# A change to a kernel

A Trainium2 kernel in raw Bass. Each change is traced through the code before it is run; then its result is given, and at the end why.

## The inputs

From the reference program:

~~~python
D_MODEL = 1024
BATCH = 1
SEQ = 512
DEPTH = 2
N_MIXERS = 4
DN_ALPHA = (2.0 * DEPTH) ** 0.25
DN_BETA = (8.0 * DEPTH) ** -0.25
LN_EPS = 1e-5
GDN_HEADS = 8
GDN_DK = D_MODEL // GDN_HEADS
GDN_DV = D_MODEL // GDN_HEADS
GDN_CONV = 4
GDN_CHUNK = 64
RET_HEADS = 4
RET_DK = D_MODEL // RET_HEADS
RET_DV = 2 * D_MODEL // RET_HEADS
RET_CHUNK = 128
RET_ROPE_BASE = 10000.0
GMLP_CHUNK = 128
GMLP_WIDTH = 2 * D_MODEL
GMLP_GROUPS = 8
SB_HEADS = 16
SB_DH = D_MODEL // SB_HEADS
SB_BLOCK = 128
FFN_HIDDEN = ((8 * D_MODEL // 3 + 255) // 256) * 256
FFN_CONV = 3
F32 = jnp.float32
DEPTH_2 = 1
HG_HEADS = 4
HG_HD = 128
HG_WIDTH = HG_HEADS * HG_HD
HG_CHUNK = 64
NSA_HEADS = 8
NSA_KV_HEADS = 2
NSA_HD = 64
NSA_GROUP = NSA_HEADS // NSA_KV_HEADS
NSA_WIDTH = NSA_HEADS * NSA_HD
NSA_KV_WIDTH = NSA_KV_HEADS * NSA_HD
N_BRANCH = 3
CMP_BLOCK = 32
CMP_STRIDE = 16
CMP_HIDDEN = 256
SLC_BLOCK = 64
SLC_TOPK = 16
SLC_Q_CHUNK = 64
WIN = 512
WIN_Q_BLOCK = 128
ROPE_DIM = NSA_HD // 4
def setup_inputs(seed=0):
    out = dict(first_inputs(seed))
    for name, value in second_inputs(seed + 1).items():
        if name != "x":
            out[name + "_2"] = value
    return out
def setup_inputs(seed=0):
    import zlib
    import numpy as np
    out = dict(_drawn_inputs(seed))
    spreads = {}
    factors = {'cond_b': 8.0,
     'ada_b': 4.429,
     'ffn_conv_b': 8.0,
     'gdn_norm_w': 8.0,
     'norm1_g_2': 6.833,
     'hg_norm_g_2': 22.073,
     'q_norm_g_2': 93.804,
     'k_norm_g_2': 30.593,
     'pe_cmp_2': 200.0,
     'norm2_g_2': 20.198,
     'conv_b_2': 20.775}
    for name, (base, spread) in spreads.items():
        noise = np.random.default_rng([zlib.crc32(name.encode()), seed]).standard_normal(out[name].shape)
        drawn = base * np.exp(spread * noise) if base else spread * noise
        out[name] = __import__('jax').numpy.asarray(drawn.astype(out[name].dtype))
    for name, factor in factors.items():
        out[name] = (out[name] * factor).astype(out[name].dtype)
    return out
~~~

## The kernel

This version passes the check below. Parts that the changes do not touch are left out, as marked.

~~~python
from contextlib import ExitStack
import numpy as np
import concourse.bass as bass
from concourse import mybir
ACT = mybir.ActivationFunctionType
ALU = mybir.AluOpType
F32 = mybir.dt.float32
I32 = mybir.dt.int32
AX = mybir.AxisListType.X
P = 128
D = 1024
T = 512
KC = D // P
# ... lines 14 to 19 left out
FC = FF // P
GH = 8
# ... lines 22 to 35 left out
        self.n, self.plan, self.engine = 0, plan, engine
    def tick(self, *name):
        self.n += 1
        if name:
            self.plan[(self.engine, *name)] = self.n
        return 1
    def mark(self, *name):
        self.plan[(self.engine, *name)] = self.n
# ... lines 44 to 74 left out
def program(nc, dr, out, plan):
    loads = load_order()
    load_at = {key: n for n, key in enumerate(loads)}
    with ExitStack() as ctx:
        def sb(name, shape, dt=F32):
            return ctx.enter_context(nc.sbuf_tensor(name, shape, dt))
        def sem(name):
            return ctx.enter_context(nc.semaphore(name))
        B = [ctx.enter_context(nc.psum_tensor(f"bank{i}", [P, 512], F32)) for i in range(8)]
        B4 = [b[:, :].rearrange("p (i c) -> p i c", c=P) for b in B]
        pe_done, act_done, dve_done, pool_done = (sem(n) for n in ("pe_done", "act_done", "dve_done", "pool_done"))
# ... lines 86 to 101 left out
        PE, AC, DV, PO = (Steps(plan, e) for e in ("pe", "act", "dve", "pool"))
        DONE = {"pe": pe_done, "act": act_done, "dve": dve_done, "pool": pool_done}
        def at(*name):
            return plan.get(name, 1)
        ring = sb("ring", [P, SLOTS, SLOT])
        XT = sb("XT", [P, KC, T])
        HT = sb("HT", [P, KC, T])
# ... lines 109 to 113 left out
        ones = sb("ones", [P, 4, P])
        sel = sb("sel", [P, GH, P])
# ... lines 116 to 118 left out
        lnp = sb("lnp", [P, 6, KC, 2])
        ffc = sb("ffc", [P, 3, FC, 2, 4])
        gconv = sb("gconv", [P, 3 * GH, 4])
        gvec = sb("gvec", [P, 16])
        cvec = sb("cvec", [P, 3, KC])
        evec = sb("evec", [P, 2, KC])
        wab = sb("wab", [P, KC, 64])
# ... lines 126 to 131 stand in the diff
            if len(shape) == 2:
                v = v.rearrange("p (a b) -> p a b", b=shape[1])
            if len(shape) == 3:
                v = v.rearrange("p (a b c) -> p a b c", b=shape[1], c=shape[2])
            return v
# ... lines 137 to 140 left out
        def begin(eng, me, stage):
            n = stages.index(stage) if stage in stages else (stages.append(stage) or len(stages) - 1)
            if n and eng is not None:
                for other, steps in (("pe", PE), ("act", AC), ("dve", DV), ("pool", PO)):
                    v = plan.get((other, "end", stages[n - 1]), 0)
                    if v:
                        eng.wait_ge(DONE[other], v)
# ... lines 148 to 172 left out
        def pe_ada_sums(pe, i, b):
            for g in range(4):
                pe.wait_ge(dve_done, at("dve", "ada", i, 4 * b + g))
                acc = acc_of(i, 4 * b + g).rearrange("p u c -> p (u c)")
                last = nc.tensor.matmul(ada_bank(b)[32 * g:32 * g + 32, :], ones[:, 0, 0:32], acc, start=True, stop=True)
            last.then_inc(pe_done, PE.tick("ada_sums", i, b))
        def act_ada_rows(act, i, b):
            act.wait_ge(pe_done, at("pe", "ada_sums", i, b))
            nc.scalar.activation(ada_rows(b), ada_bank(b)[:, :], ACT.Copy).then_inc(act_done, AC.tick("ada_rows", i, b))
        def pe_ada_columns(pe, i, b):
            pe.wait_ge(act_done, at("act", "ada_rows", i, b))
            for u in range(4):
                last = nc.tensor.transpose(ada_turned(i, b)[:, u, :], ada_rows(b)[:, u * P:(u + 1) * P], ident[:, :])
            last.then_inc(pe_done, PE.tick("ada_columns", i, b))
        def dve_ada_columns(dve, i, b):
            dve.wait_ge(pe_done, at("pe", "ada_columns", i, b))
            for g in range(4):
                c = 16 * b + 4 * g
                nc.vector.tensor_tensor(mod[:, i, c:c + 4], ada_turned(i, b)[:, :, 32 * g], ada_b[:, i, c:c + 4], ALU.add).then_inc(dve_done, DV.tick())
            dve.wait_ge(dve_done, DV.n)
            c = 16 * b
            nc.vector.tensor_scalar(mod1[:, i, c:c + 16], mod[:, i, c:c + 16], 1.0, None, ALU.add).then_inc(dve_done, DV.tick("mod", i, c + 16))
# ... lines 195 to 205 left out
        before, bias1 = small[:, 56:64], small[:, 48:56]
# ... lines 207 to 264 left out
        def dve_first(dve):
# ... lines 266 to 274 left out
            def modulated(n):
# ... lines 276 to 278 left out
            for m, l in enumerate(FIRST):
# ... lines 280 to 283 left out
                nc.vector.reduce_sum(total, B4[FIRST_BANK[m]][:, :, 0::32], AX).then_inc(dve_done, DV.tick())
# ... lines 285 to 295 left out
        def dve_ada(dve, i, l, k0=0, k1=KC):
            n = load_at[("ada", i, l)]
            e = int(i == 2)
            if k0 == 0:
                dve.wait_ge(ring_full[n % SLOTS], landed(n))
                if i and l >= LATE:
                    dve.wait_ge(pe_done, at("pe", "ada_columns", i, (l - LATE) // 4))
                elif i == 1 and l < 2:
                    dve.wait_ge(pe_done, at("pe", "ada", 0, 10 + l))
                elif i == 2:
                    dve.wait_ge(pe_done, at("pe", "ada_columns", 1, 2))
# ... lines 307 to 310 left out
            acc = acc_of(i, l)
            for k in range(k0, k1):
                if k == 0:
                    ins = nc.vector.tensor_scalar(acc, w[:, :, 0, :], evec[:, e, 0:1], None, ALU.mult)
                else:
                    dve.wait_ge(dve_done, ada_step[0])
                    ins = nc.vector.scalar_tensor_tensor(out=acc, in0=w[:, :, k, :], scalar=evec[:, e, k:k + 1], in1=acc,
# ... lines 318 to 322 left out
        squares = [region(19456 + n * T, T) for n in range(2)]
# ... lines 324 to 329 stand in the diff
        def out_weights(pe, tag, n, k):
# ... lines 331 to 333 left out
        def out_steps(pe, tag, n, bank, src, k0, k1, first, last):
            for k in range(k0, k1):
                ins = nc.tensor.matmul(B[bank][:, :], out_weights(pe, tag, n, k), src(k), start=(first and k == k0), stop=(last and k == k1 - 1))
# ... lines 337 to 357 left out
        def dve_ahead(dve, tag, i, n, bank):
            g = mod1 if i < 2 else mod
            dve.wait_ge(pe_done, at("pe", tag, "ahead", n))
            dve.wait_ge(pool_done, at("pool", "gdn", "scaled", KC - 1))
            nc.vector.scalar_tensor_tensor(out=XT[:, n, :], in0=B[bank][:, :], scalar=g[:, i, 16 + n:17 + n], in1=XT[:, n, :],
                                           op0=ALU.mult, op1=ALU.add).then_inc(dve_done, DV.tick(tag, "ahead", n))
        def pe_gdn_out(pe):
# ... lines 365 to 369 left out
            for m, n in enumerate(OUT_ORDER):
                bank = GDN_BANK[n]
# ... lines 372 to 395 left out
        def pe_mix_proj(pe, c, n):
# ... lines 397 to 405 left out
            bank = B[6 * c + n % 2]
# ... lines 407 to 419 left out
        def act_mix_out(act):
            tag, norm, keep = "mix_out", "norm5", up_hooks(act, 2)
            begin(act, "act", tag)
            def square(c, n):
# ... lines 424 to 465 left out
        def dve_mix_out(dve):
            tag, norm = "mix_out", "norm5"
            begin(dve, "dve", tag)
            first, second = dve_weights(dve, 2, 0)
# ... lines 470 to 477 left out
            def normed(c, n):
# ... lines 479 to 504 left out
        def pe_sums(pe, tag, last_chunk, has_mean, has_squares=True):
# ... lines 506 to 514 left out
            if has_squares:
                pe.wait_ge(act_done, at("act", tag, "square", KC - 1))
                nc.tensor.matmul(B[3][:, :], ones[:, 1, :], squares[(KC - 1) % 2], start=False, stop=True)\
                    .then_inc(pe_done, PE.tick(tag, "sums", KC - 1))
            PE.mark("end", tag)
        def act_residual(act, tag, order):
            begin(act, "act", tag)
            for m, n in enumerate(order):
# ... lines 523 to 525 left out
                nc.scalar.activation(squares[m % 2], XT[:, n, :], ACT.Square).then_inc(act_done, AC.tick(tag, "square", m))
            AC.mark("end", tag)
# ... lines 528 to 541 stand in the diff
            pe.wait_ge(act_done, at("act", norm, "modulated" if norm == "norm4" else "left", k))
        def up_bank(j):
# ... lines 544 to 548 left out
        def pe_up(pe, i):
            tag, norm = f"up{i}", ("norm0", "norm2", "norm5")[i]
            begin(None, None, tag)
            def product(j, name, out_, w, x, first, inputs=None):
                for k in range(4):
                    if inputs is not None:
                        wait_input(pe, norm, inputs + k)
# ... lines 556 to 616 left out
        def pe_down(pe, i, has_mean, has_squares=True):
# ... lines 618 to 626 left out
            for p in range(KC // 2):
# ... lines 628 to 660 left out
                    m4()
                pe.wait_ge(dve_done, at("dve", tag, "t", p))
# ... lines 663 to 671 stand in the diff
            def square(m):
                act.wait_ge(dve_done, at("dve", tag, "res", ORDER[m]))
                if m >= 2:
                    act.wait_ge(dve_done, at("dve", tag, "sq_sum", max(m - 2, 1)))
                nc.scalar.activation(squares[m % 2], XT[:, ORDER[m], :], ACT.Square).then_inc(act_done, AC.tick(tag, "square", m))
            for p in range(KC // 2):
# ... lines 678 to 685 left out
                nc.scalar.activation(up_m1[0], B[p % 2][:, 0:TH], ACT.Copy).then_inc(act_done, AC.tick(tag, "m1", p))
                act.wait_ge(pe_done, at("pe", tag, "M7", p))
                nc.scalar.activation(up_m7, B[4 + p % 2][:, 0:TH], ACT.Copy).then_inc(act_done, AC.tick(tag, "m7", p))
# ... lines 689 to 692 left out
        def down_weights(dve, i, p):
# ... lines 694 to 708 left out
            def second():
# ... lines 710 to 720 left out
            return first, second, third, sum_1, sum_3
        def dve_down(dve, i, gate, mi, has_mean, has_squares=True):
# ... lines 723 to 728 stand in the diff
                if half == 2:
                    x = x.rearrange("p (a t) -> p a t", a=2)
                ins = nc.vector.scalar_tensor_tensor(out=x, in0=src, scalar=g[:, mi, gate + n:gate + n + 1], in1=x, op0=ALU.mult, op1=ALU.add)
                ins.then_inc(dve_done, DV.tick(tag, *name) if name else DV.tick())
            def taken(n):
                m = n_sum[0]
                n_sum[0] += 1
                if has_mean and 0 < m < KC - 1:
                    dve.wait_ge(dve_done, DV.n)
                    nc.vector.tensor_tensor(x_sum, XT[:, ORDER[0], :] if m == 1 else x_sum, XT[:, n, :], ALU.add)\
                        .then_inc(dve_done, DV.tick(tag, "x_sum", m))
            for p in range(KC // 2):
                Bg, Bx, a, b = B[p % 2], B[4 + p % 2], 2 * p, 2 * p + 1
                if p:
# ... lines 743 to 749 stand in the diff
                    dve.wait_ge(pool_done, at("pool", ("norm0", "norm2")[i], "affine"))
                add(a, 0, Bg[:, 0:TH], g, ("c11", p))
# ... lines 752 to 771 left out
                add(b, 2, up_U2.rearrange("p (a t) -> p a t", a=1).to_broadcast([P, 2, TH]), g, ("res", b))
                add(a, 1, up_U2, g)
# ... lines 774 to 783 stand in the diff
        ffn_u = region(FC * T + 2 * T, 2, T)
        up_T = [region(13312 + 1024 * n, 4, TH) for n in range(4)]
# ... lines 786 to 790 left out
        ORDER = (1, 0, 3, 2, 5, 4, 7, 6)
# ... lines 792 to 812 left out
        def dve_square_sum(dve, tag, n):
            if 0 < n < KC - 1:
                dve.wait_ge(act_done, at("act", tag, "square", n))
                if n > 1:
# ... lines 817 to 822 stand in the diff
                dve_modulation(dve, g, b, i, sc, sh)
            if scaled is not None:
                nc.vector.tensor_scalar(comb_v[:, 2, :], g, ALPHA if scaled else 1.0, None, ALU.mult).then_inc(dve_done, DV.tick())
                nc.vector.tensor_scalar(comb_v[:, 3, :], b, ALPHA if scaled else 1.0, None, ALU.mult).then_inc(dve_done, DV.tick())
        def dve_modulation(dve, g, b, i, sc, sh):
            m1 = mod1[:, i, sc:sc + KC]
            nc.vector.tensor_tensor(comb_v[:, 0, :], g, m1, ALU.mult).then_inc(dve_done, DV.tick())
            nc.vector.tensor_tensor(comb_v[:, 1, :], b, m1, ALU.mult).then_inc(dve_done, DV.tick())
            dve.wait_ge(dve_done, DV.n)
            nc.vector.tensor_tensor(comb_v[:, 1, :], comb_v[:, 1, :], mod[:, i, sh:sh + KC], ALU.add).then_inc(dve_done, DV.tick())
# ... lines 833 to 841 stand in the diff
                dve.wait_ge(dve_done, DV.n)
                nc.vector.tensor_scalar(rstd[:, cols], rstd[:, cols], 0.0, None, ALU.max).then_inc(dve_done, DV.tick(tag, "var", c))
            parts = [(0, n, n + 1) for n in range(4)] + [(0, 4, 6), (0, 6, 8)] + [(1, n, n + 2) for n in range(0, KC, 2)]
            def wide(v, part):
                c, n0, n1 = part
                return v[:, HALVES[c]].rearrange("p (a t) -> p a t", a=1).to_broadcast([P, n1 - n0, TH])
            def centre(part):
                c, n0, n1 = part
                x = XT[:, n0:n1, HALVES[c]]
                nc.vector.tensor_tensor(x, x, wide(B[2], part), ALU.subtract).then_inc(dve_done, DV.tick(tag, "centred", c, n0))
            centre(parts[0])
            centre(parts[1])
            for m, part in enumerate(parts):
                c, n0, n1 = part
                x = XT[:, n0:n1, HALVES[c]]
                if n0 == 0:
                    dve.wait_ge(act_done, at("act", tag, "rstd", c))
                dve.wait_ge(dve_done, at("dve", tag, "centred", c, n0))
                nc.vector.tensor_tensor(x, x, wide(rstd, part), ALU.mult).then_inc(dve_done, DV.tick(tag, "normed", c, n0))
                if n1 == n0 + 2:
                    DV.mark(tag, "normed", c, n0 + 1)
# ... lines 863 to 884 stand in the diff
            nc.scalar.activation(out_, src, ACT.Ln, bias=gvec[:, eps:eps + 1]).then_inc(act_done, AC.tick())
            act.wait_ge(act_done, AC.n)
            return nc.scalar.activation(out_, out_, ACT.Exp, scale=-0.5)
        def act_layer_norm(act, tag, stats, hooks):
            begin(None, None, tag)
            act_root_tables()
            act.wait_ge(pe_done, at("pe", stats, "sums", KC - 1))
            for c, cols in enumerate(HALVES):
                nc.scalar.activation(mean2[:, cols], B[2][:, cols], ACT.Square).then_inc(act_done, AC.tick(tag, "mean2", c))
            for c, cols in enumerate(HALVES):
                act.wait_ge(dve_done, at("dve", tag, "var", c))
                act_rsqrt(act, rstd[:, cols], rstd[:, cols], 4).then_inc(act_done, AC.tick(tag, "rstd", c))
            for c, cols in enumerate(HALVES):
                for n in range(KC):
                    act.wait_ge(dve_done, at("dve", tag, "normed", c, n))
                    nc.scalar.activation(HT[:, n, cols], XT[:, n, cols], ACT.Identity, bias=comb_v[:, 1, n:n + 1], scale=comb_v[:, 0, n:n + 1])\
                        .then_inc(act_done, AC.tick(tag, READY[c], n))
# ... lines 902 to 923 stand in the diff
                pool.wait_ge(act_done, at("act", tag, after, n))
                nc.gpsimd.tensor_scalar(XT[:, n, :], XT[:, n, :], comb_v[:, 2, n:n + 1], comb_v[:, 3, n:n + 1], ALU.mult, ALU.add)\
# ... lines 926 to 951 stand in the diff
                dve.wait_ge(dve_done, DV.n)
# ... lines 953 to 957 left out
        def dve_weights(dve, i, j):
# ... lines 959 to 970 left out
            def second():
# ... lines 972 to 991 left out
        def dve_up(dve, i):
            tag, norm = f"up{i}", ("norm0", "norm2", "norm5")[i]
# ... lines 994 to 1026 left out
            def ada(j, half):
                first_blocks = {1: (0, 0, 2), 2: (0, 2, 5), 3: (0, 5, 8), 7: (1, 0, 4), 8: (1, 4, 8)}
                step = 2 * j + half - 1
# ... lines 1030 to 1035 left out
            for j in range(FC + 1):
                if j < FC:
                    Bg, Bx = up_bank(j), B[2 + j % 2]
                    first, second = dve_weights(dve, i, min(j + 1, FC - 1))
# ... lines 1040 to 1406 left out
        def act_gdn(act):
# ... lines 1408 to 1485 left out
            def square(h, u):
# ... lines 1487 to 1625 left out
        def dve_gdn(dve):
# ... lines 1627 to 1715 left out
            def normed(h):
# ... lines 1717 to 1851 left out
        def pool_gdn(pool):
# ... lines 1853 to 1913 left out
            def scaled(n):
# ... lines 1915 to 2050 left out
        def act_ret_out(act):
            begin(None, None, "ret_out")
            def square(m):
# ... lines 2054 to 2176 left out
        def pe_ret(pe):
            begin(None, None, "ret")
            def mean(h):
# ... lines 2180 to 2264 left out
            for h in range(RH):
                X = 4 - 4 * (h % 2)
# ... lines 2267 to 2293 left out
        def dve_ret(dve):
# ... lines 2295 to 2335 left out
            def rope(h, parts=(0, 2)):
                X = 4 - 4 * (h % 2)
# ... lines 2338 to 2348 left out
            def centred(h):
                X = 4 - 4 * (h % 2)
# ... lines 2351 to 2360 left out
            def scaled(h):
# ... lines 2362 to 2384 left out
            for h in range(RH):
                X = 4 - 4 * (h % 2)
# ... lines 2387 to 2466 left out
        def act_ret(act):
# ... lines 2468 to 2484 left out
            for h in range(RH):
                X, Y = 4 - 4 * (h % 2), 4 * (h % 2)
# ... lines 2487 to 2491 left out
                for a in range(2):
                    act.wait_ge(pe_done, at("pe", "ret", "M2", "v", h, a))
                    nc.scalar.activation(ret_V[:, a, 0:TH], B[Y + a][:, 0:TH], ACT.Copy).then_inc(act_done, AC.tick("ret", "v", h, a))
# ... lines 2495 to 2502 left out
                for c in range(4):
                    act.wait_ge(pe_done, at("pe", "ret", "o", h, c))
                    nc.scalar.activation(OT_r[:, 4 * h + c, :], B[X + c][:, :], ACT.Copy).then_inc(act_done, AC.tick("ret", "o", h, c))
# ... lines 2506 to 2529 left out
        angle = [region(21504 + n * T, T) for n in range(4)]
# ... lines 2531 to 2552 stand in the diff
                    w = slot_of(pe, key).rearrange("p (k n) -> p k n", k=KC)
                    last = nc.tensor.matmul(bank[:, :], HT[:, k, x * P:(x + 1) * P], w[:, k, :], start=(k == 0), stop=(k == KC - 1))
                elif kind == "v":
                    w = slot_of(pe, key)[:, 0:KC * 280].rearrange("p (k n) -> p k n", k=KC)
                    last = nc.tensor.matmul(bank[:, 0:280], HT[:, k, x * P:(x + 1) * P], w[:, k, :], start=(k == 0), stop=(k == KC - 1))
                else:
                    w = units(pe, key)
                    u = x if kind == "c" else "qfgn".index(kind)
                    last = nc.tensor.matmul(bank[:, :], w[:, u, k, :], HT[:, k, :], start=(k == 0), stop=(k == KC - 1))
                if k == KC - 1:
                    last.then_inc(pe_done, PE.tick("mix", "unit", c))
                    if kind == "n" or (kind in "icv" and x == 3):
                        used(key)
            steps[0] = max(steps[0], n)
# ... lines 2567 to 2573 stand in the diff
                    ins = nc.scalar.activation(KH[:, x, :], bank[:, :], ACT.Sigmoid, scale=-1.0)
                elif kind in "qg":
                    ins = nc.scalar.activation((QH if kind == "q" else GH_)[:, x, :], bank[:, :], ACT.Silu)
                elif kind == "v":
                    ins = nc.scalar.activation(VSW[:, x, :], bank[:, 0:280], ACT.Copy)
# ... lines 2579 to 2581 left out
                ins.then_inc(act_done, AC.tick("mix", "unit", c))
            units_out[0] = max(units_out[0], n)
        def act_logf(act, h):
            act_root_tables()
            act.wait_ge(dve_done, at("dve", "mix", "f", h))
            nc.scalar.activation(BH[:, h, :], BH[:, h, :], ACT.Ln).then_inc(act_done, AC.tick("mix", "logf", h))
# ... lines 2588 to 2592 left out
        def dve_f(dve, h):
            e0, e1 = small[:, 4:8], small[:, 8:12]
            dve.wait_ge(act_done, at("act", "mix", "unit", UNITS.index(("f", h))))
            nc.vector.tensor_scalar(BH[:, h, :], BH[:, h, :], e1[:, h:h + 1], e0[:, h:h + 1], ALU.mult, ALU.add)
            nc.vector.tensor_scalar(KH[:, h, :], KH[:, h, :], e1[:, h:h + 1], None, ALU.mult).then_inc(dve_done, DV.tick("mix", "f", h))
        def dve_scan(dve, h):
            dve.wait_ge(act_done, at("act", "mix", "logf", h))
            dve.wait_ge(dve_done, DV.n)
            nc.vector.tensor_tensor_scan(NXT_B[:, h, :], hreset, BH[:, h, :], 0.0, ALU.mult, ALU.add).then_inc(dve_done, DV.tick("mix", "scan", h))
        def dve_angles(dve, n):
            if n == 0:
                dve.wait_ge(nsa_tables_in, 16)
            else:
                dve.wait_ge(dve_done, at("dve", "mix", "angle", n - 1))
# ... lines 2607 to 2627 left out
        def dve_mix_front(dve):
            def step(ins):
# ... lines 2630 to 2659 left out
        def pe_hg(pe):
# ... lines 2661 to 2663 left out
            for h in range(HH):
                for t, (kind, x) in enumerate(TASKS):
                    if kind == "diag":
                        pe.wait_ge(pool_done, at("pool", "hg", "k", h, t))
# ... lines 2668 to 2673 left out
                    elif kind == "level":
                        pe.wait_ge(pool_done, at("pool", "hg", "k", h, t))
                        pe.wait_ge(dve_done, at("dve", "hg", "q", h, t))
                        ql, kl = tiles(hgb["QL"]), tiles(hgb["KL"])
                        for i in range(NT):
                            last = nc.tensor.matmul(B4[1 + x % 2][:, i, :], kl[:, i, :], ql[:, i, :], start=True, stop=True)
# ... lines 2680 to 2685 stand in the diff
                    if kind != "qe":
                        pe_fill(pe, steps, fill_to(h, FILL_SLOT[t]))
                pe.wait_ge(act_done, at("act", "hg", "kd", h))
                if h == 0:
                    pe.wait_ge(act_done, at("act", "mix", "unit", UNITS.index(("i", 3))))
# ... lines 2691 to 2706 left out
                nc.tensor.matmul(B[5][:, :], ones[:, 3, :], hgb["AT"], start=True, stop=True).then_inc(pe_done, PE.tick("hg", "oss", h))
# ... lines 2708 to 3107 left out
        def dve_nsa(dve):
            begin(dve, "dve", "nsa")
            def step(ins):
# ... lines 3111 to 3148 left out
            def scaled(n):
# ... lines 3150 to 3178 left out
            def normed(n):
# ... lines 3180 to 3200 left out
            for n, (r, parts) in enumerate(ITEMS):
# ... lines 3202 to 3212 left out
                if r and n == FIRST_OF[r] + 1:
                    dve.wait_ge(pe_done, at("pe", "nsa", "pv", LAST_OF[r - 1]))
                    nc.vector.tensor_copy(HT[half(0), 3 + r, :], B[4][half(0), :]).then_inc(dve_done, DV.tick("nsa", "o", r - 1))
# ... lines 3216 to 3218 left out
            nc.vector.tensor_copy(HT[half(0), 7, HALVES[1]], B[4][half(0), HALVES[1]]).then_inc(dve_done, DV.tick("nsa", "o", 3))
            DV.mark("end", "nsa")
        def pool_nsa(pool):
# ... lines 3222 to 3225 left out
            ins.then_inc(pool_done, PO.tick("nsa", "zeros"))
# ... lines 3227 to 3235 left out
        def _(pe):
# ... lines 3237 to 3247 left out
            begin(None, None, "norm2"); PE.mark("end", "norm2")
            pe_up(pe, 1)
# ... lines 3250 to 3257 stand in the diff
            begin(None, None, "norm5")
            pe_up(pe, 2)
            pe_down(pe, 2, False, False)
        @block.sync
        def _(sp):
# ... lines 3263 to 3269 left out
            for n in issued:
# ... lines 3271 to 3274 left out
                if n == SLOTS:
# ... lines 3276 to 3279 left out
                    for c in range(KC // 2):
                        sp.dma_start(XT[:, 2 * c:2 * c + 2, :], dr["xT"][:, 2 * c:2 * c + 2, :]).then_inc(x_in[c], 16)
# ... lines 3282 to 3310 left out
        def _(act):
# ... lines 3312 to 3320 left out
            act_ret(act)
            act_ret_out(act)
# ... lines 3323 to 3330 stand in the diff
            act_nsa(act)
            act_mix_out(act)
            act_up(act, 2)
            act_down(act, 2, False)
            for n in ORDER:
                act.wait_ge(dve_done, at("dve", "down2", "res", n))
                act.dma_start(out[:, n, :], XT[:, n, :]).then_inc(stored, 16)
            act.wait_ge(stored, 16 * KC)
        @block.vector
        def _(dve):
# ... lines 3341 to 3348 left out
            dve_layer_norm(dve, "norm0", "gdn_out", 0, 0, 32, 24, True)
            dve_up(dve, 0)
            dve_down(dve, 0, 40, 0, True)
            dve_layer_norm(dve, "norm1", "down0", 1, 1, 8, 0, True)
            dve_ret(dve)
            dve_ret_out(dve)
# ... lines 3355 to 3362 stand in the diff
            dve_up(dve, 2)
            dve_down(dve, 2, 40, 2, False, False)
        @block.gpsimd
        def _(pool):
            PO.mark("end", "cond")
# ... lines 3368 to 3370 left out
            pool_layer_norm(pool, "norm0")
            PO.mark("end", "up0")
            PO.mark("end", "down0")
            pool_layer_norm(pool, "norm1")
            pool_ret(pool)
            PO.mark("end", "ret_out")
# ... lines 3377 to 3383 stand in the diff
            for s in ("mix_out", "norm5", "up2", "down2"):
                PO.mark("end", s)
# ... lines 3386 to 3520 left out
~~~

## The check

Each version is built for the chip and then run in the instruction-level simulator with its race detector on. The run must end, and the outputs must be finite and agree with the reference within bounds. A version can fail by a data race, a semaphore race, a deadlock, NaN or inf, wrong values, a read of memory that it has not written, or a refusal by the build. The simulator fills memory that was never written with NaN and refuses most reads of bytes that still belong to an earlier tile.

## Change 1, to the kernel above

~~~diff
--- before.py
+++ after.py
@@ -126,6 +126,8 @@
         small = sb("small", [P, 64])
         rqk = sb("rqk", [P, 16])
         comb_v = sb("comb_v", [P, 4, KC])
+        weigh = sb("weigh", [P, 4, KC])
+        weigh_sums = sb("weigh_sums", [P, 4])
         def region(offset, *shape):
             size = int(np.prod(shape))
             v = arena[:, offset:offset + size]
@@ -324,6 +326,10 @@
         rstd = region(18944, T)
         mean2 = region(18432, T)
         x_sum, sq_sum = mean2, rstd
+        SECOND = "down1"
+        G_ONE, G_TWO, G_SQ = 3, 1, 0
+        sum_gx, sum_bx, sum_gq = region(17536, T), sel[:, 0:4, :].rearrange("p i c -> p (i c)"), region(12800, T)
+        second, second_b, mean = region(0, T), region(T, T), region(2 * T, T)
         OUT_ORDER = (4, 0, 5, 1, 2, 6, 3, 7)
         GDN_BANK = {4: 0, 5: 1, 0: 4, 1: 5, 2: 6, 6: 0, 3: 4, 7: 1}
         AHEAD_OUT = 4
@@ -528,14 +534,15 @@
         def pe_keep_clock(pe, n):
             for _ in range(n):
                 nc.tensor.matmul(B[6][:, 0:P], ident[:, :], ident[:, :], start=True, stop=True)
-        def pe_squares(pe, tag):
-            for n in range(KC):
-                pe.wait_ge(act_done, at("act", "norm3", "square", n))
-                nc.tensor.matmul(B[3][:, :], ones[:, 1, :], squares[n % 2], start=(n == 0), stop=(n == KC - 1))\
-                    .then_inc(pe_done, PE.tick(tag, "sums", n))
-                if n == 4:
-                    pe_ada_columns(pe, 2, 2)
-            PE.mark("end", tag)
+        def pe_weighted_sums(pe):
+            pe.wait_ge(dve_done, at("dve", SECOND, "weights"))
+            nc.tensor.matmul(B[5][:, 0:3], ones[:, 1, :], weigh_sums[:, 0:3], start=True, stop=True).then_inc(pe_done, PE.tick("norm3", "constants"))
+            pe.wait_ge(dve_done, at("dve", SECOND, "gx", ORDER[-1]))
+            nc.tensor.matmul(B[4][:, :], ones[:, 1, :], sum_gx, start=True, stop=True).then_inc(pe_done, PE.tick("norm3", "gx"))
+            pe.wait_ge(dve_done, at("dve", SECOND, "gq", KC - 1))
+            nc.tensor.matmul(B[0][:, :], ones[:, 1, :], sum_gq, start=True, stop=True).then_inc(pe_done, PE.tick("norm3", "gq"))
+            pe.wait_ge(dve_done, at("dve", SECOND, "bx", ORDER[-1]))
+            nc.tensor.matmul(B[7][:, :], ones[:, 1, :], sum_bx, start=True, stop=True).then_inc(pe_done, PE.tick("norm3", "bx"))
         HALVES = (slice(0, TH), slice(TH, T))
         READY = ("left", "modulated")
         def wait_input(pe, norm, k):
@@ -663,9 +670,11 @@
                 pe.wait_ge(dve_done, at("dve", tag, "S4", p))
                 product(p, "M3", Bg[:, TH:T], dn_S4, lambda k: hidden[:, KH2 + k, TH:T], False)
             pe_sums(pe, tag, ORDER[-1], has_mean, has_squares)
+            if tag == SECOND:
+                pe_weighted_sums(pe)
             if i < 2:
                 pe_ada_sums(pe, i + 1, 2)
-                pe_keep_clock(pe, 9 if i == 0 else 20)
+                pe_keep_clock(pe, 9)
         def act_down(act, i, has_squares=True):
             tag = f"down{i}"
             begin(None, None, tag)
@@ -723,6 +732,9 @@
             tag = f"down{i}"
             g = mod1 if mi < 2 else mod
             n_sum = [0]
+            weighted = tag == SECOND
+            if weighted:
+                dve_second_weights(dve)
             def add(n, half, src, gated, name=None):
                 cols = (slice(0, TH), slice(TH, T), slice(0, T))[half]
                 x = XT[:, n, cols]
@@ -743,7 +755,11 @@
                     down_weights(dve, i, p)[1]()
                     down_weights(dve, i, p)[2]()
                 if has_squares and p:
+                    if weighted:
+                        dve_weighted_square(dve, 2 * p - 2)
                     dve_square_sum(dve, tag, 2 * p - 2)
+                    if weighted:
+                        dve_weighted_square(dve, 2 * p - 1)
                     dve_square_sum(dve, tag, 2 * p - 1)
                 dve.wait_ge(pe_done, at("pe", tag, "M2", p))
                 if p == 0 and i < 2:
@@ -774,10 +790,19 @@
                 taken(b)
                 if has_squares and p == KC // 2 - 1:
                     dve_square_sum(dve, tag, KC - 2)
+                if weighted:
+                    dve_weighted(dve, "gx", b)
                 dve.wait_ge(pe_done, at("pe", tag, "M3", p))
                 dve.wait_ge(dve_done, DV.n)
                 add(a, 1, Bg[:, TH:T], g, ("res", a))
                 taken(a)
+                if weighted:
+                    dve_weighted(dve, "gx", a)
+                    if p == KC // 2 - 1:
+                        dve_weighted_square(dve, KC - 2)
+                        dve_weighted_square(dve, KC - 1)
+                    dve_weighted(dve, "bx", b)
+                    dve_weighted(dve, "bx", a)
             DV.mark("end", tag)
         hidden = region(0, FC, T)
         ffn_y = region(FC * T, 2, T)
@@ -817,6 +842,34 @@
                     dve.wait_ge(dve_done, at("dve", tag, "sq_sum", n - 1))
                 nc.vector.tensor_tensor(sq_sum, squares[0] if n == 1 else sq_sum, squares[n % 2], ALU.add)\
                     .then_inc(dve_done, DV.tick(tag, "sq_sum", n))
+        def dve_second_weights(dve):
+            g, b = lnp[:, 3, :, 0], lnp[:, 3, :, 1]
+            nc.vector.tensor_tensor(weigh[:, G_SQ, :], g, g, ALU.mult).then_inc(dve_done, DV.tick())
+            nc.vector.scalar_tensor_tensor(out=weigh[:, G_TWO, :], in0=g, scalar=2.0, in1=b, op0=ALU.mult, op1=ALU.mult).then_inc(dve_done, DV.tick())
+            nc.vector.tensor_tensor(weigh[:, 2, :], b, b, ALU.mult).then_inc(dve_done, DV.tick())
+            dve.wait_ge(dve_done, DV.n)
+            nc.vector.tensor_scalar(weigh[:, G_ONE, :], weigh[:, G_SQ, :], 2.0, None, ALU.mult).then_inc(dve_done, DV.tick())
+            nc.vector.reduce_sum(weigh_sums[:, 0:3], weigh[:, 0:3, :], AX).then_inc(dve_done, DV.tick(SECOND, "weights"))
+            dve.wait_ge(dve_done, DV.n)
+            dve.wait_ge(pe_done, at("pe", "ada_columns", 2, 1))
+        def dve_weighted(dve, name, n):
+            acc, c = (sum_gx, G_ONE) if name == "gx" else (sum_bx, G_TWO)
+            dve.wait_ge(dve_done, DV.n)
+            if n == ORDER[0]:
+                ins = nc.vector.tensor_scalar(acc, XT[:, n, :], weigh[:, c, n:n + 1], None, ALU.mult)
+            else:
+                ins = nc.vector.scalar_tensor_tensor(out=acc, in0=XT[:, n, :], scalar=weigh[:, c, n:n + 1], in1=acc, op0=ALU.mult, op1=ALU.add)
+            ins.then_inc(dve_done, DV.tick(SECOND, name, n))
+        def dve_weighted_square(dve, m):
+            n = ORDER[m]
+            dve.wait_ge(act_done, at("act", SECOND, "square", m))
+            if m == 0:
+                ins = nc.vector.tensor_scalar(sum_gq, squares[0], weigh[:, G_SQ, n:n + 1], None, ALU.mult)
+            else:
+                dve.wait_ge(dve_done, DV.n)
+                ins = nc.vector.scalar_tensor_tensor(out=sum_gq, in0=squares[m % 2], scalar=weigh[:, G_SQ, n:n + 1], in1=sum_gq,
+                                                     op0=ALU.mult, op1=ALU.add)
+            ins.then_inc(dve_done, DV.tick(SECOND, "gq", m))
         def dve_combine(dve, which, i, sc, sh, scaled):
             g, b = lnp[:, which, :, 0], lnp[:, which, :, 1]
             if sc is not None:
@@ -833,9 +886,6 @@
         def dve_layer_norm(dve, tag, stats, which, i, sc, sh, scaled):
             begin(None, None, tag)
             dve_combine(dve, which, i, sc, sh, scaled)
-            if not scaled:
-                dve_whole_norm(dve, tag)
-                return
             for c, cols in enumerate(HALVES):
                 dve.wait_ge(act_done, at("act", tag, "mean2", c))
                 nc.vector.tensor_tensor(rstd[:, cols], B[3][:, cols], mean2[:, cols], ALU.subtract).then_inc(dve_done, DV.tick())
@@ -863,22 +913,64 @@
                 if m + 2 < len(parts):
                     centre(parts[m + 2])
             DV.mark("end", tag)
-        def dve_whole_norm(dve, tag):
-            dve.wait_ge(act_done, at("act", tag, "mean2"))
+        def dve_two_norms(dve):
+            begin(None, None, "norm3")
+            dve_combine(dve, 3, 2, None, None, False)
+            dve_combine(dve, 4, 2, 8, 0, None)
+            dve.wait_ge(act_done, at("act", "norm3", "mean2"))
             nc.vector.tensor_tensor(rstd, B[3][:, :], mean2, ALU.subtract).then_inc(dve_done, DV.tick())
             dve.wait_ge(dve_done, DV.n)
-            nc.vector.tensor_scalar(rstd, rstd, 0.0, None, ALU.max).then_inc(dve_done, DV.tick(tag, "var"))
+            nc.vector.tensor_scalar(rstd, rstd, 0.0, None, ALU.max).then_inc(dve_done, DV.tick("norm3", "var"))
+            dve.wait_ge(pe_done, at("pe", "norm3", "constants"))
+            nc.vector.tensor_copy(weigh_sums[:, 0:3], B[5][:, 0:3]).then_inc(dve_done, DV.tick("norm3", "constants"))
+            dve.wait_ge(dve_done, DV.n)
+            dve.wait_ge(pe_done, at("pe", "norm3", "gx"))
+            dve.wait_ge(act_done, at("act", "norm3", "mean"))
+            nc.vector.scalar_tensor_tensor(out=second, in0=mean, scalar=weigh_sums[:, 0:1], in1=B[4][:, :], op0=ALU.mult, op1=ALU.subtract)\
+                .then_inc(dve_done, DV.tick())
+            dve.wait_ge(dve_done, DV.n)
+            nc.vector.tensor_tensor(second, second, mean, ALU.mult).then_inc(dve_done, DV.tick())
+            dve.wait_ge(dve_done, DV.n)
+            dve.wait_ge(pe_done, at("pe", "norm3", "gq"))
+            nc.vector.tensor_tensor(second, second, B[0][:, :], ALU.add).then_inc(dve_done, DV.tick())
+            dve.wait_ge(pe_done, at("pe", "norm3", "bx"))
+            nc.vector.scalar_tensor_tensor(out=second_b, in0=mean, scalar=weigh_sums[:, 1:2], in1=B[7][:, :], op0=ALU.mult, op1=ALU.subtract)\
+                .then_inc(dve_done, DV.tick())
+            dve.wait_ge(act_done, at("act", "norm3", "rstd"))
+            dve.wait_ge(dve_done, DV.n)
+            nc.vector.tensor_tensor(second, second, rstd, ALU.mult).then_inc(dve_done, DV.tick())
+            dve.wait_ge(dve_done, DV.n)
+            nc.vector.tensor_tensor(second, second, second_b, ALU.subtract).then_inc(dve_done, DV.tick())
+            dve.wait_ge(dve_done, DV.n)
+            nc.vector.tensor_tensor(second, second, rstd, ALU.mult).then_inc(dve_done, DV.tick())
+            dve.wait_ge(dve_done, DV.n)
+            nc.vector.tensor_scalar(second, second, weigh_sums[:, 2:3], 0.0, ALU.add, ALU.max).then_inc(dve_done, DV.tick("norm3", "square"))
+            def centre(n):
+                nc.vector.tensor_tensor(XT[:, n, :], XT[:, n, :], B[2][:, :], ALU.subtract).then_inc(dve_done, DV.tick("norm3", "centred", n))
+            def norm(n):
+                dve.wait_ge(dve_done, at("dve", "norm3", "centred", n))
+                nc.vector.tensor_tensor(XT[:, n, :], XT[:, n, :], rstd, ALU.mult).then_inc(dve_done, DV.tick("norm3", "normed", n))
+            def scale(n):
+                if n:
+                    dve.wait_ge(pool_done, at("pool", "norm3", "affine", n))
+                nc.vector.scalar_tensor_tensor(out=HT[:, n, :], in0=XT[:, n, :], scalar=comb_v[:, 0, n:n + 1], in1=second,
+                                               op0=ALU.mult, op1=ALU.mult).then_inc(dve_done, DV.tick("norm4", "normed", n))
+            centre(0)
+            norm(0)
+            dve.wait_ge(dve_done, DV.n)
+            nc.vector.tensor_scalar(XT[:, 0, :], XT[:, 0, :], comb_v[:, 2, 0:1], comb_v[:, 3, 0:1], ALU.mult, ALU.add).then_inc(dve_done, DV.tick())
+            centre(1)
+            norm(1)
+            dve.wait_ge(act_done, at("act", "norm4", "rstd"))
             for n in range(KC):
-                nc.vector.tensor_tensor(XT[:, n, :], XT[:, n, :], B[2][:, :], ALU.subtract).then_inc(dve_done, DV.tick())
-                if n == 3:
-                    dve.wait_ge(act_done, at("act", tag, "rstd"))
-                    dve.wait_ge(dve_done, DV.n)
-                    for m in range(4):
-                        nc.vector.tensor_tensor(XT[:, m, :], XT[:, m, :], rstd, ALU.mult).then_inc(dve_done, DV.tick(tag, "normed", m))
-                if n > 3:
-                    dve.wait_ge(dve_done, DV.n)
-                    nc.vector.tensor_tensor(XT[:, n, :], XT[:, n, :], rstd, ALU.mult).then_inc(dve_done, DV.tick(tag, "normed", n))
-            DV.mark("end", tag)
+                scale(n)
+                if n + 2 < KC:
+                    centre(n + 2)
+                    norm(n + 2)
+            dve_ada_columns(dve, 2, 2)
+            DV.mark("end", "norm3")
+            begin(None, None, "norm4")
+            DV.mark("end", "norm4")
         def act_root_tables():
             nc.scalar.preload_act_table_set("natural_log_exp_and_others")
         def act_rsqrt(act, out_, src, eps):
@@ -902,22 +994,24 @@
                     if (c, n) in hooks:
                         hooks[(c, n)]()
             AC.mark("end", tag)
-        def act_square_norm(act, tag, stats):
-            begin(None, None, tag)
+        def act_two_norms(act, stats):
+            begin(None, None, "norm3")
             act_root_tables()
             act.wait_ge(pe_done, at("pe", stats, "sums", KC - 1))
-            nc.scalar.activation(mean2, B[2][:, :], ACT.Square).then_inc(act_done, AC.tick(tag, "mean2"))
-            act.wait_ge(dve_done, at("dve", tag, "var"))
-            act_rsqrt(act, rstd, rstd, 4).then_inc(act_done, AC.tick(tag, "rstd"))
+            nc.scalar.activation(mean2, B[2][:, :], ACT.Square).then_inc(act_done, AC.tick("norm3", "mean2"))
+            nc.scalar.activation(mean, B[2][:, :], ACT.Copy).then_inc(act_done, AC.tick("norm3", "mean"))
+            act.wait_ge(dve_done, at("dve", "norm3", "var"))
+            act_rsqrt(act, rstd, rstd, 4).then_inc(act_done, AC.tick("norm3", "rstd"))
+            act_ada_rows(act, 2, 2)
+            AC.mark("end", "norm3")
+            begin(None, None, "norm4")
+            act.wait_ge(dve_done, at("dve", "norm3", "square"))
+            act_rsqrt(act, second, second, 5).then_inc(act_done, AC.tick("norm4", "rstd"))
             for n in range(KC):
-                act.wait_ge(dve_done, at("dve", tag, "normed", n))
-                if n >= 2:
-                    act.wait_ge(pe_done, at("pe", "norm4", "sums", n - 2))
-                nc.scalar.activation(squares[n % 2], XT[:, n, :], ACT.Square, bias=comb_v[:, 3, n:n + 1], scale=comb_v[:, 2, n:n + 1])\
-                    .then_inc(act_done, AC.tick(tag, "square", n))
-                if n == 2:
-                    act_ada_rows(act, 2, 2)
-            AC.mark("end", tag)
+                act.wait_ge(dve_done, at("dve", "norm4", "normed", n))
+                nc.scalar.activation(HT[:, n, :], HT[:, n, :], ACT.Identity, bias=comb_v[:, 1, n:n + 1])\
+                    .then_inc(act_done, AC.tick("norm4", "modulated", n))
+            AC.mark("end", "norm4")
         def pool_layer_norm(pool, tag, after="modulated"):
             begin(None, None, tag)
             for n in range(KC):
@@ -926,26 +1020,13 @@
                     .then_inc(pool_done, PO.tick(tag, "affine", n))
             PO.mark(tag, "affine")
             PO.mark("end", tag)
-        def act_rms(act, tag, stats):
-            begin(None, None, tag)
-            act.wait_ge(pe_done, at("pe", stats, "sums", KC - 1))
-            act_rsqrt(act, rstd, B[3][:, :], 5).then_inc(act_done, AC.tick(tag, "rstd"))
-            for n in range(KC):
-                act.wait_ge(dve_done, at("dve", tag, "normed", n))
-                nc.scalar.activation(HT[:, n, :], HT[:, n, :], ACT.Identity, bias=comb_v[:, 1, n:n + 1])\
-                    .then_inc(act_done, AC.tick(tag, "modulated", n))
-            AC.mark("end", tag)
-        def dve_rms(dve, tag, which, sc, sh, affine):
-            begin(None, None, tag)
-            dve_combine(dve, which, 2, sc, sh, None)
-            dve_ada_columns(dve, 2, 2)
-            dve.wait_ge(act_done, at("act", tag, "rstd"))
-            dve.wait_ge(dve_done, DV.n)
-            for n in range(KC):
-                dve.wait_ge(pool_done, at("pool", affine, "affine", n))
-                nc.vector.scalar_tensor_tensor(out=HT[:, n, :], in0=XT[:, n, :], scalar=comb_v[:, 0, n:n + 1], in1=rstd,
-                                               op0=ALU.mult, op1=ALU.mult).then_inc(dve_done, DV.tick(tag, "normed", n))
-            DV.mark("end", tag)
+        def pool_two_norms(pool):
+            begin(None, None, "norm3")
+            for n in range(1, KC):
+                pool.wait_ge(dve_done, at("dve", "norm3", "normed", n))
+                nc.gpsimd.tensor_scalar(XT[:, n, :], XT[:, n, :], comb_v[:, 2, n:n + 1], comb_v[:, 3, n:n + 1], ALU.mult, ALU.add)\
+                    .then_inc(pool_done, PO.tick("norm3", "affine", n))
+            PO.mark("end", "norm3")
         def conv(dve, out_, src, taps, width):
             nc.vector.tensor_scalar(out_, src[:, :], taps(width - 1), None, ALU.mult).then_inc(dve_done, DV.tick())
             for j in range(1, width):
@@ -2531,22 +2612,25 @@
         hreset = region(21504 + 4 * T, T)
         UNITS = [("f", 0), ("q", 0), ("g", 0), ("n", 0), ("f", 1)] + [("i", x) for x in range(4)] + [("q", 1), ("g", 1), ("n", 1)]
         UNITS += [(kind, x) for x in (2, 3) for kind in "fqgn"] + [(kind, x) for kind in "cv" for x in range(4)]
-        AHEAD = 3 * KC
+        FRONT = 3
+        AHEAD = 5 * KC
         HG_SLOTS = 18
         FILL_TO = [96, 132, 168, KC * len(UNITS)]
         def fill_to(h, s):
             first = FILL_TO[h - 1] if h else AHEAD
             return first + (FILL_TO[h] - first) * (s + 1) // HG_SLOTS
+        def unit_bank(c):
+            return B[(6, 7, 4, 3)[c] if c < 4 else 6 + c % 2]
         def units_done(h, s):
             return fill_to(h, s) // KC
         def pe_fill(pe, steps, n):
             for step in range(steps[0], n):
-                c, k = step // KC, step % KC
+                c, k = (step % FRONT, step // FRONT) if step < FRONT * KC else (step // KC, step % KC)
                 kind, x = UNITS[c]
-                bank = B[6 + c % 2]
+                bank = unit_bank(c)
                 key = {"i": ("mix_hi", 0), "c": ("mix_c", 0), "v": ("mix_v", 0)}.get(kind, ("mix", x))
-                if k == 0 and c >= 2:
-                    pe.wait_ge(act_done, at("act", "mix", "unit", c - 2))
+                if k == 0 and c >= 4:
+                    pe.wait_ge(act_done, at("act", "mix", "unit", 0 if c == 4 else c - 2))
                 if c == 0:
                     wait_input(pe, "norm4", k)
                 if kind == "i":
@@ -2567,7 +2651,7 @@
         def act_units(act, units_out, n):
             for c in range(units_out[0], n):
                 kind, x = UNITS[c]
-                bank = B[6 + c % 2]
+                bank = unit_bank(c)
                 act.wait_ge(pe_done, at("pe", "mix", "unit", c))
                 if kind == "f":
                     nc.scalar.activation(BH[:, x, :], bank[:, :], ACT.Sigmoid).then_inc(act_done, AC.tick())
@@ -2680,6 +2764,8 @@
                         last.then_inc(pe_done, PE.tick("hg", "task", h, t))
                     elif kind == "kd":
                         pe.wait_ge(dve_done, at("dve", "hg", "q", h, t))
+                        if h == 0:
+                            pe.wait_ge(act_done, at("act", "mix", "unit", 3))
                         for i in range(NT):
                             last = nc.tensor.transpose(B4[3][:, i, :], tiles(HP[t % 3])[:, i, :], ident[:, :])
                         last.then_inc(pe_done, PE.tick("hg", "task", h, t))
@@ -3250,8 +3336,10 @@
             pe_down(pe, 1, True)
             begin(None, None, "norm3"); PE.mark("end", "norm3")
             begin(None, None, "norm4")
-            pe_squares(pe, "norm4")
-            pe_keep_clock(pe, 11)
+            pe.wait_ge(dve_done, at("dve", "norm3", "constants"))
+            pe_ada_columns(pe, 2, 2)
+            PE.mark("end", "norm4")
+            pe_keep_clock(pe, 30)
             pe_hg(pe)
             pe_nsa(pe)
             pe_mix_out(pe)
@@ -3323,8 +3411,7 @@
             act_layer_norm(act, "norm2", "ret_out", up_hooks(act, 1))
             act_up(act, 1)
             act_down(act, 1)
-            act_square_norm(act, "norm3", "down1")
-            act_rms(act, "norm4", "norm4")
+            act_two_norms(act, "down1")
             nc.scalar.activation(small[:, 4:8], lbl[:, 0, :], ACT.Exp).then_inc(act_done, AC.tick())
             nc.scalar.activation(small[:, 8:12], lbl[:, 1, :], ACT.Exp).then_inc(act_done, AC.tick("bounds"))
             act_hg(act)
@@ -3355,8 +3442,7 @@
             dve_layer_norm(dve, "norm2", "ret_out", 2, 1, 32, 24, True)
             dve_up(dve, 1)
             dve_down(dve, 1, 40, 1, True)
-            dve_layer_norm(dve, "norm3", "down1", 3, 2, None, None, False)
-            dve_rms(dve, "norm4", 4, 8, 0, "norm3")
+            dve_two_norms(dve)
             dve_hg(dve)
             dve_nsa(dve)
             dve_mix_out(dve)
@@ -3377,7 +3463,7 @@
             pool_layer_norm(pool, "norm2")
             PO.mark("end", "up1")
             PO.mark("end", "down1")
-            pool_layer_norm(pool, "norm3", "square")
+            pool_two_norms(pool)
             PO.mark("end", "norm4")
             pool_hg(pool)
             pool_nsa(pool)
~~~

### Trace

1. Hunks in order.
 - `weigh` [P,4,8] and `weigh_sums` [P,4] are added.
 - Names are added: `sum_gx` at arena 17536, `sum_bx` over `sel[:, 0:4, :]`, `sum_gq` at 12800, and `second`, `second_b`, `mean` at 0, 512, 1024.
 - `pe_squares` becomes `pe_weighted_sums`, writing B[5], B[4], B[0], B[7]; `pe_down` calls it and shortens `pe_keep_clock`.
 - `dve_down` gains the weighted accumulations.
 - The DVE helpers and `dve_two_norms` are added; `dve_whole_norm` goes.
 - `act_two_norms` and `pool_two_norms` replace the old ACT and Pool norm pieces for norm3 and norm4; `dve_rms` goes too.
 - `pe_fill` and `act_units` use `unit_bank` (6, 7, 4, 3, then 6 + c % 2), `FRONT`, and `AHEAD` of 40.
 - `kd` gains a wait on unit 3.
 - The engine programs call the new functions.

2. Algebra. With y = g(x−m)r + b, mean(y²) = r²[mean(g²x²) − 2m·mean(g²x) + m²·mean(g²)] + r[mean(2gbx) − m·mean(2gb)] + mean(b²). Slots 0, 1, 2, 3 of `weigh` hold g², 2gb, b², 2g². `second` = (m·C0 − GX)·m + GQ, and GX already carries the 2. `second_b` = m·C1 − BX. Then r, minus `second_b`, r again, plus C2 and max 0. The signs agree. `ones[:, 1, :]` is the matrix that already forms the mean square, so the scale matches. Epsilon columns 4 and 5 keep their two norms.

3. Are `squares` overwritten before the new reader? ACT `square(m)` waits for `sq_sum` max(m−2, 1). At p=1 DVE issues wsq(0), wsq(1), sq_sum(1); m=2 and m=3 wait for sq_sum 1, after both. At p=2 it issues wsq(2), sq_sum(2), wsq(3), sq_sum(3); m=4 waits for sq_sum 2, after wsq(2). At the end, wsq(6) and wsq(7) wait for their ACT squares; square 7 needs `res` 6, issued above them. Nothing rewrites `squares` in the new norms. This closes.

4. Accumulator starts. `ORDER` is (1,0,3,2,5,4,7,6), so n=1 is the first b: `tensor_scalar` initialises `sum_gx` and `sum_bx`; m=0 initialises `sum_gq`. Each later step has `dve.wait_ge(dve_done, DV.n)`, which covers the same-engine read-after-write that the Trainium skill's Vector page says DRAIN does not protect. `weigh[:, 0:3, :]` is also waited for before `reduce_sum`.

5. Arena. With FC 22 (FFN 2816), `hidden` covers 0..11264, `ffn_y` 11264..12288 and `ffn_u` 12288..13312. `sum_gq` at 12800..13312 takes `ffn_u`'s second half, an up-stage buffer whose results feed the matmuls that DVE has waited for by p=1. `mean` enters `hidden` only after ACT waits for `sums` KC−1, which PE issues after all down products; TensorE matmuls complete in order. `sum_gx` at 17536..18048 lies above `up_T` (ends 17408) and below `mean2` (18432). The owners of 17408..18432 are left out. `dve.wait_ge(pe_done, at("pe", "ada_columns", 2, 1))` guards ada rows held in `sel[:, 0:4, :]`, which `sum_bx` takes, and not this range. A later `act_ada_rows(2, 2)` waits for `ada_sums`, behind the gx matmul on PE, so an overlap would still be ordered.

6. `sum_bx` destroys half of `sel`. Is `sel` read afterwards? It is sized by GH, the first mixer's heads; its readers are in lines left out. No printed later line reads it.

7. PSUM in `pe_weighted_sums`. The last down group p=3 uses B[1] and B[5]. PE reaches the constants matmul after `pe_sums` has waited for square 7, hence for `res` 6, behind DVE's reads of B[5]. B[4] and B[0] served p=2. The sequence then runs `pe_ada_sums(2, 2)` into `ada_bank(2)`, whose number is left out. It cannot be B[6] without `pe_keep_clock` destroying it in the old order too. The added wait on `constants` before `pe_ada_columns` protects B[5], fitting `ada_turned` being there. The number itself is not shown.

8. The chain in `dve_two_norms`. DVE waits for `mean2`, reads B[3], posts `var`, copies constants over `weigh_sums` after PE's constants matmul, waits for `gx` and `mean`, and so on. ACT writes `mean` before waiting for `var`. ACT's reads of B[2] end before `centre(0)`, since DVE waited for `mean`; the Trainium skill's PSUM rule against two engines on one bank and quadrant is met. Could it deadlock? PE columns need ACT rows, which need `var`; DVE reaches `constants` without PE columns; ACT waits for `square`, which needs only `rstd` and the sums. No cycle. At most one tensor input of each DVE op is PSUM.

9. Affine order. Chunk 0: centre, norm, wait, then `tensor_scalar`; `norm(1)` waits on a later tick before `scale(0)`. Chunks 1 to 7: Pool waits for `normed`, DVE's `scale` waits for `affine`. Middle trip n=3 scales 3, then centres and norms 5. Last trip n=7 needs Pool's chunk 7, whose `normed` was issued at n=5. ACT adds bias to `HT[n]` after its `normed`. `comb_v` rows 0 and 1 use mod columns 0..15, so late block 2 is not needed early.

10. Is `ada_turned(2, 2)` overwritten before the now later `dve_ada_columns`? The early fill writes 6, 7, 4, 3; with B[5] as step 7 suggests, no printed write reaches it before DVE's hg work.

11. Fill. Steps 0..23 map to c = step % 3, k = step // 3: each k has c=0 first, so `wait_input` covers c=1 and c=2. The `ticks` come at 21, 22, 23 in unit order. Writes to B[7], B[4], B[3] follow `modulated` 0, hence DVE's reads of bx, gx and variance. Unit 4 (bank 6) waits for unit 0; unit 5 (bank 7) waits for unit 3, implying unit 1; unit 6 waits for unit 4. B[3] before `kd` has the wait on unit 3, which also implies unit 2's read of B[4]. The diagonal task's bank is left out.

12. Names. `pool_two_norms` drops the bare `affine` mark for norm3; its shown readers use norm0 and norm2. `("norm4", "sums")` had its waiter removed too.

13. Weighing. No certain fault appears. The riskiest new access is `ada_turned(2, 2)` against the B[5] constants, closed by the wait on `constants`; the unseen users of `sel` and `ada_bank(2)` carry the remaining doubt. The forecast is a pass.

Verdict before the run: it passes the check (chance of passing: 72 in 100).

### Result

The version passed the check. It also gave the right result on a Trainium2 chip.

## Why change 1 passed

A near version failed with a data race:

~~~text
PsumBankConflict: PSUM bank conflict (core 0): PE WRITE(bank5) and the earlier DVE READ(bank5) both use PSUM bank 5, partitions 0-31, and nothing orders them: the earlier instruction is DVE instruction #2011 and engine PE is only synchronized with DVE instructions through #2010.
Prior Instruction I-16920 : DVE TensorCopy wait:S[pe_done]>=995 out=[dt.float32@weigh_sums_set:[[4, 128], [1, 3]]] in=[dt.float32@bank5_set:[[512, 128], [1, 3]]]  update:S[dve_done]++1
[cut]
~~~

From that version to this one:

~~~diff
--- before.py
+++ after.py
@@ -3337,4 +3337,5 @@
             begin(None, None, "norm3"); PE.mark("end", "norm3")
             begin(None, None, "norm4")
+            pe.wait_ge(dve_done, at("dve", "norm3", "constants"))
             pe_ada_columns(pe, 2, 2)
             PE.mark("end", "norm4")
~~~

The riskiest place is bank 5, which serves two uses in a row. `pe_weighted_sums` puts the weighted constants there with `nc.tensor.matmul(B[5][:, 0:3], ...)`, and DVE copies them into `weigh_sums`. PE then runs `pe_ada_columns(pe, 2, 2)`, which likely writes the same bank, since the two versions differ only in the wait before it.

Without `pe.wait_ge(dve_done, at("dve", "norm3", "constants"))`, PE's latest knowledge of DVE comes through ACT; its own earlier waits, such as those for `gx`, `gq` and `bx`, name DVE steps before `var`. `pe_ada_columns` waits for `ada_rows`; ACT issues it after `rstd`, which waits for `var`. DVE ticks `var` immediately before the copy. The message shows that gap of one: the read is #2011, and PE is synchronized only through #2010, which is likely `var`. The prior instruction is named: a TensorCopy from bank5 into `weigh_sums`.

The added wait puts the copy's completion before the transposes. The rule is in the message and the Trainium skill's PSUM page: accesses by two engines to one bank and quadrant must be ordered. No cycle follows, because DVE reaches the copy without needing the columns. The near version on a chip: not run.

The trace in hindsight. The forecast was right. Step 7 decided it: it read the wait on `constants` as protecting B[5], and step 8 showed that the wait closes no cycle. Steps 7 and 10 inferred from the added wait that `ada_turned(2, 2)` lies in bank 5, since its definition is left out; the PE WRITE(bank5) in the message supports this. Step 5 rested on unseen users of the arena near 17536 and 12800, step 6 on unseen readers of `sel`, and step 11 left the diagonal task's bank open. The pass settles these and `ada_bank(2)` for the simulator; the correct result on the chip is a separate observation.

To carry over. When a change gives a PSUM bank a new short use between two old ones, check that what the next writer waits for covers the new reader itself, directly or through another engine, and not merely an instruction just before it.
